# A change to a kernel

A Trainium2 kernel in raw Bass. Each change is traced through the code before it is run; then its result is given, and at the end why.

## The inputs

From the reference program:

~~~python
D_MODEL = 1024
BATCH = 1
SEQ = 512
DEPTH = 1
HEAD_DIM = 64
N_HEADS_NSA = 8
N_KV_NSA = 2
G_NSA = N_HEADS_NSA // N_KV_NSA
N_HEADS_SWA = 8
N_KV_SWA = 2
G_SWA = N_HEADS_SWA // N_KV_SWA
D_NSA = N_HEADS_NSA * HEAD_DIM
D_SWA = N_HEADS_SWA * HEAD_DIM
D_MIX = D_NSA + D_SWA
N_HEADS_TOTAL = N_HEADS_NSA + N_HEADS_SWA
KV_NSA = N_KV_NSA * HEAD_DIM
KV_SWA = N_KV_SWA * HEAD_DIM
N_NSA_BRANCHES = 3
IN_SPLITS = (D_NSA,) + (KV_NSA,) * (2 * N_NSA_BRANCHES) + (N_HEADS_NSA * N_NSA_BRANCHES, D_SWA, KV_SWA, KV_SWA)
N_IN = sum(IN_SPLITS)
CMP_LEN = 32
CMP_STRIDE = 16
CMP_HIDDEN = 256
SEL_LEN = 64
SEL_TOPK = 16
SEL_CHUNK = 64
NSA_WINDOW = 512
SWA_WINDOW = 128
BLOCK_Q = 128
N_EXPERTS = 16
N_GROUPS = 4
EXPERTS_PER_GROUP = N_EXPERTS // N_GROUPS
TOP_K = 2
D_EXPERT = 512
EPS = 1e-6
NEG_INF = -1e30
ATTN_SCALE = HEAD_DIM ** -0.5
kernel_name = 'hybrid_nsa_swa_sink_grouped_moe_adaln'
~~~

The reference program's inputs, by name, type and shape:

~~~text
x: float32 [1, 512, 1024]
c: float32 [1, 1024]
w_router: float32 [1024, 16]
ada_w: float32 [1, 1024, 6144]
ada_b: float32 [1, 6144]
norm1_g: float32 [1, 1024]
norm2_g: float32 [1, 1024]
w_in: float32 [1, 1024, 2072]
w_out: float32 [1, 1024, 1024]
nsa_q_gain: float32 [1, 64]
nsa_k_gain: float32 [1, 3, 64]
cmp_pos_k: float32 [1, 32, 64]
cmp_pos_v: float32 [1, 32, 64]
cmp_w1_k: float32 [1, 2048, 256]
cmp_w2_k: float32 [1, 256, 64]
cmp_w1_v: float32 [1, 2048, 256]
cmp_w2_v: float32 [1, 256, 64]
swa_q_gain: float32 [1, 64]
swa_k_gain: float32 [1, 64]
swa_sinks: float32 [1, 8]
beta_nsa: float32 [1, 512]
beta_swa: float32 [1, 512]
moe_w1: float32 [1, 16, 1024, 512]
moe_w3: float32 [1, 16, 1024, 512]
moe_w2: float32 [1, 16, 512, 1024]
~~~

## The kernel

This version passes the check below. Parts that the changes do not touch are left out, as marked.

~~~python
from contextlib import ExitStack
import concourse.bass as bass
from concourse import mybir
ALU = mybir.AluOpType
ACT = mybir.ActivationFunctionType
AX = mybir.AxisListType
F32 = mybir.dt.float32
BF16 = mybir.dt.bfloat16
I32 = mybir.dt.int32
U32 = mybir.dt.uint32
P = 128
T, D = 512, 1024
TT = T // P
KD = D // P
DH = 64
HN, HS, KV = 8, 8, 2
GQ = HN // KV
AUG = DH + 2
CMP_LEN, CMP_STRIDE, CMP_HID = 32, 16, 256
NC = (T - CMP_LEN) // CMP_STRIDE + 1
SWA_WINDOW = 128
NE, NG, EPG, DE = 16, 4, 4, 512
EPS = 1e-6
NEG = -1e30
C_QN, C_KC, C_VC, C_KSL, C_VSL, C_KW, C_VW, C_GATE, C_QS, C_KS, C_VS = (
# ... lines 26 to 29 left out
MAXB = (2 * T) // P + NE - 1
def decoder_layer(nc, x, c, w_router, ada_w, ada_b, norm1_g, norm2_g, w_in, w_out, nsa_q_gain, nsa_k_gain,
                  cmp_pos_k, cmp_pos_v, cmp_w1_k, cmp_w2_k, cmp_w1_v, cmp_w2_v, swa_q_gain, swa_k_gain,
                  swa_sinks, beta_nsa, beta_swa, moe_w1, moe_w3, moe_w2, out, taps=None):
# ... lines 34 to 36 left out
    with ctx:
        def sb(name, shape, dt=F32):
            return ctx.enter_context(nc.sbuf_tensor(name, shape, dt))
        def sem(name):
            return ctx.enter_context(nc.semaphore(name))
        x_sb = sb("x_sb", [P, TT, D])
        norm_x = sb("norm_x", [P, TT, D])
        featT = sb("featT", [P, KD, T])
        ring = sb("ring", [P, 2, 12288])
# ... lines 46 to 48 left out
        gate2_row = sb("gate2_row", [P, D])
# ... lines 50 to 59 left out
        ident = sb("ident", [P, P])
# ... lines 61 to 65 left out
        mod_col = sb("mod_col", [P, 4 * KD])
# ... lines 67 to 69 left out
        junk = stage[:, 0, 0:D]
        hstat = sb("hstat", [P, TT, N_R])
        hrstd = sb("hrstd", [P, TT, N_R])
        att = stage[:, :, :].rearrange("p b n -> p (b n)")
        def view(at, *shape):
            n = 1
            for d in shape:
                n *= d
            v = att[:, at[0]:at[0] + n]
            at[0] += n
            if len(shape) == 2:
                v = v.rearrange("p (a b) -> p a b", a=shape[0])
            if len(shape) == 3:
                v = v.rearrange("p (a b c) -> p a b c", a=shape[0], b=shape[1])
            return v
        at = [0]
        qhat = view(at, 2, TT, AUG)
        qT = view(at, 2, T)
        probs = view(at, 4, T)
        probsT = view(at, 2, T)
        zT = probs.rearrange("p a b -> p (a b)")[:, 0:2 * T].rearrange("p (a b) -> p a b", a=2)
        kchat = view(at, KV, AUG)
        assert at[0] <= 6144
# ... lines 93 to 106 left out
        squares = norm_x[:, :, :].rearrange("p i (c n) -> p (i c) n", c=2)
        cmpmask = sb("cmpmask", [P, TT, NC])
        causal = sb("causal", [P, P], BF16)
        before = sb("before", [P, P], BF16)
        allmask = sb("allmask", [P, P], BF16)
        tpos = sb("tpos", [P, TT])
        tpos_i = sb("tpos_i", [P, TT], I32)
        cpos = sb("cpos", [P, 1])
        cpos_i = sb("cpos_i", [P, 1], I32)
# ... lines 116 to 119 left out
        sums = sb("sums", [P, 4, 2])
        fac = sb("fac", [P, 4, 2])
        esink = sb("esink", [P, 4, 2])
        kcss = sb("kcss", [P, 4])
        cmp_w1 = ring[:, 0, 0:CMP_LEN * CMP_HID].rearrange("p (l n) -> p l n", l=CMP_LEN)
# ... lines 125 to 132 stand in the diff
        aff, first, second, gate, cand, aff2 = [view(at, TT, NE) for _ in range(6)]
        top1, top2, gscore, gsel, gcand = [view(at, TT, NG) for _ in range(5)]
        orstd = view(at, 2 * TT)
# ... lines 136 to 142 stand in the diff
        S2 = [ctx.enter_context(nc.psum_tensor(f"score{i}", [P, 2, 512], F32)) for i in range(2)]
        banks = [S2[0][:, 0, :], S2[0][:, 1, :], S2[1][:, 0, :], S2[1][:, 1, :]]
        banks += [ctx.enter_context(nc.psum_tensor(f"bank{i}", [P, 512], F32))[:, :] for i in range(4, 8)]
        s_small = sem("s_small")
        s_x = sem("s_x")
# ... lines 148 to 179 left out
        s_out = sem("s_out")
# ... lines 181 to 255 left out
        r_xh = sem("r_xh")
        r_tr = sem("r_tr")
        r_ev_a = sem("r_ev_a")
        r_ev_v = sem("r_ev_v")
        r_lg = sem("r_lg")
        r_lm = sem("r_lm")
# ... lines 262 to 275 stand in the diff
        ada_t = ada_w[0].rearrange("(k p) n -> k p n", p=P)
        win_t = w_in[0].rearrange("(k p) n -> p k n", p=P)
        def REST(eng, body, last=GQ):
            with eng.Fori(1, last) as i:
                body(i, False)
        KSRC = [(C_KSL, R_KSL, 2), (C_KW, R_KW, 3), (C_KS, R_KS, 5)]
        V_COL = {0: C_VSL, 1: C_VW, 2: C_VS}
        def swap_kv(cols, swapped):
            if swapped:
                return cols.rearrange("p (v s d) -> p s v d", v=KV, s=2)
            return cols.rearrange("p (s v d) -> p s v d", v=KV, s=2)
# ... lines 287 to 292 stand in the diff
            sp.dma_start(vrow[0:8, :], c.rearrange("a (r n) -> (a r) n", n=P)).then_inc(s_small, 16)
            sp.dma_start(vrow[8:16, :], norm1_g.rearrange("a (r n) -> (a r) n", n=P)).then_inc(s_small, 16)
            sp.dma_start(vrow[16:24, :], norm2_g.rearrange("a (r n) -> (a r) n", n=P)).then_inc(s_small, 16)
            for b in range(2):
                half = slice(b * GQ * DH, (b + 1) * GQ * DH)
                sp.dma_start(vrow[24:28, b * DH:(b + 1) * DH], beta_nsa[0, half].rearrange("(i d) -> i d", d=DH)).then_inc(s_small, 16)
                sp.dma_start(vrow[28:32, b * DH:(b + 1) * DH], beta_swa[0, half].rearrange("(i d) -> i d", d=DH)).then_inc(s_small, 16)
            sp.dma_start(pos_row[:, 0:DH], cmp_pos_k[0]).then_inc(s_small, 16)
            sp.dma_start(pos_row[:, DH:P], cmp_pos_v[0]).then_inc(s_small, 16)
            def load_ada(n):
                g, k = n // KD, n % KD
                if n >= 3:
                    sp.wait_ge(s_ada_used, n - 2)
                sp.dma_start(stage[:, n % 3, :], ada_t[k, :, g * 2048:(g + 1) * 2048]).then_inc(s_ada_w[n % 3], 16)
            for n in range(3):
                load_ada(n)
            sp.dma_start(x_sb[:], x_t).then_inc(s_x, 16)
            for n in range(3, KD):
                load_ada(n)
            for g, (c0, w) in enumerate(W_GROUPS[:3]):
                sp.dma_start(w_stage[:, g, :, 0:w], win_t[:, :, c0:c0 + w]).then_inc(s_win[g], 16)
            for n in range(KD, 3 * KD):
                load_ada(n)
            sp.wait_ge(s_pj, 5 * TT)
            for n, (w1, w2) in enumerate(((cmp_w1_k, cmp_w2_k), (cmp_w1_v, cmp_w2_v))):
# ... lines 318 to 323 stand in the diff
                    rows = w_out[0, g * 512 + b * 256:g * 512 + (b + 1) * 256, :]
                    sp.dma_start(w_out_sb[b * DH:(b + 1) * DH, 4 * g:4 * g + 4, :], rows.rearrange("(i d) n -> d i n", d=DH)).then_inc(s_wo, 16)
            def load_expert(e, b):
                for m, w in enumerate((moe_w1, moe_w3, moe_w2)):
                    sp.dma_start(exp_w[b][m], w[0, bass.ds(e, 1)].rearrange("a (k p) n -> p (a k) n", p=P)).then_inc(e_w[b], 16)
            sp.wait_ge(w_pv, 16)
# ... lines 330 to 347 stand in the diff
                step.n += 1
                ins.then_inc(s_act, 1)
                act.wait_ge(s_act, step.n)
            step.n = 0
            gains = [nsa_q_gain[0:1], nsa_k_gain[0, 0:1], nsa_k_gain[0, 1:2], nsa_k_gain[0, 2:3], swa_q_gain[0:1], swa_k_gain[0:1]]
            for n, g in enumerate(gains):
                act.dma_start(gain_row[n:n + 1, 0:DH], g).then_inc(s_small, 16)
            act.dma_start(sinks[:], swa_sinks.broadcast_to([P, HS])).then_inc(s_sinks, 16)
# ... lines 356 to 359 left out
            nc.scalar.activation(cond_e[:], vcol[:, 0:8], ACT.Exp, scale=-1.0).then_inc(s_ce, 1)
            act.wait_ge(s_x, 16)
            for i in range(TT):
                nc.scalar.activation(norm_x[:, i, :], x_sb[:, i, :], ACT.Square, accum_out=ssq[:, i:i + 1]).then_inc(s_ssq, 1)
            act.wait_ge(s_modc, 1)
            for k in range(1, KD, 2):
                act.wait_ge(s_tr, k + 1)
                nc.scalar.activation(featT[:, k, :], banks[k % 4][:], ACT.Identity, scale=mod_col[:, k:k + 1],
                                     bias=mod_col[:, 8 + k:9 + k]).then_inc(s_u_a, 1)
            for g, (c0, n) in enumerate(W_GROUPS):
                for i in range(1, TT, 2):
                    act.wait_ge(s_pj, g * TT + i + 1)
                    lo = 0
                    if g == 1:
                        lo = 2 * P
                        nc.scalar.activation(swap_kv(proj[:, i, C_KC:C_KC + lo], True), swap_kv(banks[4 + i][:, 0:lo], False), ACT.Copy)
                    nc.scalar.activation(proj[:, i, c0 + lo:c0 + n], banks[4 + i][:, lo:n], ACT.Copy).then_inc(s_pje_a, 1)
                act.wait_ge(s_pje_v, 2 * (g + 1))
                act.wait_ge(s_pje_a, 2 * (g + 1))
                at0, c1, w1 = [(0, C_QN, 512), (0, C_KSL, 128), (512, C_KW, 128), (2048, C_QS, 512), (1024, C_KS, 128)][g]
                if g == 1:
                    act.wait_ge(s_hred, 1)
                nc.scalar.activation(sqf[:, at0:at0 + TT * w1].rearrange("p (i n) -> p i n", i=TT), proj[:, :, c1:c1 + w1],
# ... lines 383 to 387 left out
            nc.scalar.activation(gates[:], proj[:, :, C_GATE:C_GATE + 3 * HN], ACT.Exp, scale=-1.0).then_inc(s_gexp, 1)
            for n in range(6):
                act.wait_ge(s_kt, n + 1)
                nc.scalar.activation(kT[0:AUG, n, :], banks[n % 2][0:AUG, :], ACT.Copy,
                                     scale=gain_col[:, KSRC[n // 2][2]:KSRC[n // 2][2] + 1]).then_inc(s_kT, 1)
            for n in range(2):
                act.wait_ge(s_zt, n + 1)
                nc.scalar.activation(zT[:, n, :], banks[2 + n][:], ACT.Copy).then_inc(s_zT, 1)
# ... lines 396 to 404 left out
            nc.scalar.activation(kcT[0:AUG, :, :], banks[6][0:AUG, 0:KV * NC].rearrange("p (a n) -> p a n", a=KV), ACT.Copy,
                                 scale=gain_col[:, 1:2]).then_inc(s_kcT, 1)
            def queries_T(i, b, qt, qT_sem, gain):
                act.wait_ge(qt, 2 * i + b + 1)
                nc.scalar.activation(qT[0:AUG, b, :], banks[7][0:AUG, :], ACT.Copy, scale=gain_col[:, gain:gain + 1]).then_inc(qT_sem, 1)
            def out_T(i, chunk, beta, sem):
                nc.scalar.activation(squares[:, bass.ds(i + chunk, 1), :].rearrange("p a n -> p (a n)"), banks[6][:], ACT.Square)
                nc.scalar.activation(featT[:, bass.ds(i + chunk, 1), :].rearrange("p a n -> p (a n)"), banks[6][:], ACT.Copy,
                                     scale=vcol[:, bass.ds(i + beta, 1)]).then_inc(sem, 1)
            def pT_out(g, q, fresh):
# ... lines 415 to 418 left out
                nc.scalar.activation(probsT[:, 1, 0:w], banks[5][:, 0:w], ACT.Copy).then_inc(n_pT_a, 1)
            def nsa(i, first):
                queries_T(i, 0, n_qt, n_qT, 0)
                queries_T(i, 1, n_qt, n_qT, 0)
                for u in range(8):
# ... lines 424 to 433 left out
                    for r in range(2):
                        ins = nc.scalar.activation(probs[:, 2 * b + r, 0:w], S2[b][:, r, 0:w], ACT.Exp,
                                                   bias=nmax[:, b, r:r + 1], accum_out=sums[:, b, r:r + 1])
# ... lines 437 to 441 left out
                    if u in (5, 6):
                        act.wait_ge(n_pct, 2 * i + u - 4)
                        nc.scalar.activation(pcT[0:NC, :], banks[7][0:NC, :], ACT.Copy).then_inc(n_pcT, 1)
# ... lines 445 to 450 left out
            def swa_evac(g, fresh):
# ... lines 452 to 454 left out
                nc.scalar.activation(probsT[:, 1, :], banks[5][:], ACT.Copy).then_inc(w_pT_a, 1)
            def swa(i, first):
                queries_T(i, 0, w_qt, w_qT, 4)
                queries_T(i, 1, w_qt, w_qT, 4)
                for u in range(4):
# ... lines 460 to 462 left out
                    for q in range(2):
                        nc.scalar.activation(probs[:, u, q * 2 * P:(q + 1) * 2 * P], banks[u][:, q * 2 * P:(q + 1) * 2 * P],
                                                   ACT.Exp, bias=nmax[:, u, q:q + 1], accum_out=sums[:, u, q:q + 1])
                    nc.scalar.activation(esink[:, u, :], nmax[:, u, 0:2], ACT.Exp,
                                         bias=sinks[:, bass.ds(i + GQ * (u % 2), 1)]).then_inc(w_p, 1)
# ... lines 468 to 477 left out
            def scaled(j):
# ... lines 479 to 481 left out
                nc.scalar.activation(o_tmp[:, j % 2, :], banks[2 * (j % 2)], ACT.Copy, scale=orstd[:, j // 2:j // 2 + 1]).then_inc(o_a, 1)
            def squares2(i):
                act.wait_ge(o_x, 2 * i + 2)
                nc.scalar.activation(junk2, x_sb[:, i, :], ACT.Square, accum_out=ssq2[:, i:i + 1]).then_inc(r_sq, 1)
                act.wait_ge(r_sq, i + 1)
            def u2_out(i):
                act.wait_ge(r_tr, i + 1)
                for k in range(4):
                    m = nc.scalar.activation(featT[:, 4 + k, i * P:(i + 1) * P], banks[5 + 2 * (i % 2)][:, k * P:(k + 1) * P],
                                             ACT.Identity, scale=mod_col[:, 20 + k:21 + k], bias=mod_col[:, 28 + k:29 + k])
# ... lines 492 to 496 left out
                if j % 2 == 1 and j >= 5:
                    u2_out((j - 5) // 2)
            squares2(3)
            u2_out(2)
# ... lines 501 to 518 stand in the diff
            nc.gpsimd.memset(acc[:, 0, :], 0.0).then_inc(s_acc0, 1)
            nc.gpsimd.memset(acc[:, 1, :], 0.0).then_inc(s_acc0, 1)
            nc.gpsimd.memset(ones[:], 1.0).then_inc(s_gp, 1)
            nc.gpsimd.memset(gain_row[:, DH:AUG], 1.0).then_inc(s_const, 1)
            nc.gpsimd.memset(minus_half[:], -0.5).then_inc(s_gp, 1)
            pool.wait_ge(s_gp, 3)
            nc.gpsimd.affine_select(out=ident[:], in_=ident[:], compare_op=ALU.not_equal, fill=1.0, base=0,
                                    pattern=[[-1, P]], channel_multiplier=1).then_inc(s_const, 1)
            pool.wait_ge(s_const, 2)
            nc.gpsimd.tensor_copy(identb[:], ident[:]).then_inc(s_const, 1)
# ... lines 529 to 534 left out
            nc.gpsimd.iota(tpos_i[:], pattern=[[P, TT]], base=0, channel_multiplier=1)
            nc.gpsimd.iota(cpos_i[:], pattern=[[0, 1]], base=CMP_LEN - 1, channel_multiplier=CMP_STRIDE).then_inc(s_poolc, 1)
            pool.wait_ge(s_poolc, 1)
            nc.gpsimd.affine_select(out=causal[:], in_=causal[:], compare_op=ALU.is_ge, fill=NEG, base=0,
                                    pattern=[[-1, P]], channel_multiplier=1)
            nc.gpsimd.affine_select(out=before[:], in_=before[:], compare_op=ALU.is_gt, fill=NEG, base=0,
                                    pattern=[[1, P]], channel_multiplier=-1)
            nc.gpsimd.affine_select(out=cmpmask[:], in_=cmpmask[:], compare_op=ALU.is_ge, fill=NEG, base=1 - CMP_LEN,
                                    pattern=[[P, TT], [-CMP_STRIDE, NC]], channel_multiplier=1)
            nc.gpsimd.affine_select(out=rowok[:], in_=rowok[:], compare_op=ALU.is_ge, fill=0.0, base=1 - CMP_LEN,
                                    pattern=[[P, TT]], channel_multiplier=1)
# ... lines 546 to 548 left out
            for h in range(HN + HS):
                slope = (slopes_nsa + slopes_swa)[h]
                nc.gpsimd.memset(augq[:, h, :, 0], slope)
                ins = nc.gpsimd.tensor_scalar(augq[:, h, :, 1], tpos[:], -slope, None, ALU.mult)
# ... lines 553 to 562 left out
            pool.wait_ge(s_hms, 1)
            nc.gpsimd.tensor_tensor(hrstd[:].rearrange("p i r -> p (i r)"), hrstd[:].rearrange("p i r -> p (i r)"),
                                    minus_half[:], ALU.pow).then_inc(s_hrs, 1)
            pool.wait_ge(s_kcms, 1)
            nc.gpsimd.tensor_tensor(kcss[0:NC, 0:2], kcss[0:NC, 0:2], minus_half[0:NC, 0:2], ALU.pow).then_inc(s_kcrs, 1)
# ... lines 568 to 578 stand in the diff
                step.n += 1
                ins.then_inc(s_dve, 1)
                dve.wait_ge(s_dve, step.n)
            step.n = 0
            dve.wait_ge(s_small_t, 1)
# ... lines 584 to 587 left out
            step(nc.vector.tensor_scalar(cond_e[:], cond_e[:], 1.0, None, ALU.add))
            step(nc.vector.reciprocal(cond_e[:], cond_e[:]))
            step(nc.vector.tensor_tensor(cond[:], cond_e[:], vcol[:, 0:8], ALU.mult))
            def ada(n):
                g, k = n // KD, n % KD
# ... lines 593 to 600 left out
                nc.vector.scalar_tensor_tensor(out=acc[:, g % 2, :], in0=stage[:, n % 3, :], scalar=cond[:, k:k + 1],
                                               in1=acc[:, g % 2, :], op0=ALU.mult, op1=ALU.add).then_inc(s_ada_used, 1)
# ... lines 603 to 605 left out
            nc.vector.tensor_scalar(rstd[:], ssq[:], 1.0 / D, EPS, ALU.mult, ALU.add).then_inc(s_ms, 1)
            dve.wait_ge(s_rs, 1)
            for i in range(TT):
                nc.vector.tensor_scalar(norm_x[:, i, :], x_sb[:, i, :], rstd[:, i:i + 1], None, ALU.mult).then_inc(s_nx, 1)
            for n in range(4, KD):
                ada(n)
            dve.wait_ge(s_mod, 1)
            nc.vector.scalar_tensor_tensor(out=mod_col[:, 0:8], in0=banks[7][:, 8:16], scalar=1.0, in1=vcol[:, 8:16],
                                           op0=ALU.add, op1=ALU.mult)
            nc.vector.tensor_copy(mod_col[:, 8:16], banks[7][:, 0:8]).then_inc(s_modc, 1)
            dve.wait_ge(s_modc, 1)
            for k in range(0, KD, 2):
                dve.wait_ge(s_tr, k + 1)
                nc.vector.tensor_scalar(featT[:, k, :], banks[k % 4][:], mod_col[:, k:k + 1], mod_col[:, 8 + k:9 + k],
                                        ALU.mult, ALU.add).then_inc(s_u_v, 1)
            n = KD
            for g, (c0, w) in enumerate(W_GROUPS):
                for i in range(0, TT, 2):
                    dve.wait_ge(s_pj, g * TT + i + 1)
                    lo = 0
                    if g == 1:
                        lo = 2 * P
                        nc.vector.tensor_copy(swap_kv(proj[:, i, C_KC:C_KC + lo], True), swap_kv(banks[4 + i][:, 0:lo], False))
                    nc.vector.tensor_copy(proj[:, i, c0 + lo:c0 + w], banks[4 + i][:, lo:w]).then_inc(s_pje_v, 1)
                    if i == 0 and g > 0:
                        dve.wait_ge(s_sq, g)
                        at0, r0, nh = [(0, R_QN, 8), (0, R_KSL, 2), (512, R_KW, 2), (2048, R_QS, 8)][g - 1]
                        nc.vector.tensor_reduce(hstat[:, :, r0:r0 + nh], sq_heads(at0, nh), AX.X, ALU.add).then_inc(s_hred, 1)
                    for _ in range(2):
                        if n < 3 * KD:
                            ada(n)
                            n += 1
                            if n == 2 * KD:
# ... lines 639 to 641 left out
                                nc.vector.tensor_copy(mod_col[:, 24:32], banks[2][:, 0:8]).then_inc(s_modc, 1)
                            if n == 3 * KD:
# ... lines 644 to 646 left out
                                nc.vector.scalar_tensor_tensor(
                                    out=mod_col[:, 16:24], in0=banks[2][:, 0:8], scalar=1.0, in1=vcol[:, 16:24],
                                    op0=ALU.add, op1=ALU.mult).then_inc(s_modc, 1)
            dve.wait_ge(s_sq, 5)
            nc.vector.tensor_reduce(hstat[:, :, R_KS:R_KS + 2], sq_heads(1024, 2), AX.X, ALU.add).then_inc(s_hred, 1)
            dve.wait_ge(s_hred, 5)
            nc.vector.tensor_scalar(hrstd[:], hstat[:], 1.0 / DH, EPS, ALU.mult, ALU.add).then_inc(s_hms, 1)
# ... lines 654 to 661 left out
            g4 = gates[:].rearrange("p i (h b) -> p i h b", b=3)
            step(nc.vector.tensor_tensor(g4[:, :, :, 0], g4[:, :, :, 0], rowok[:].unsqueeze(2).broadcast_to([P, TT, HN]), ALU.mult))
            dve.wait_ge(s_hrs, 1)
            for n in range(6):
# ... lines 666 to 669 left out
                nc.vector.tensor_tensor(khat[:, n % 2, :, 0:DH], proj[:, :, c0 + v * DH:c0 + (v + 1) * DH],
                                        hrstd[:, :, r0 + v:r0 + v + 1].broadcast_to([P, TT, DH]), ALU.mult).then_inc(s_khat, 1)
            dve.wait_ge(s_zT, 2)
            for v in range(KV):
                win = zT[:, v, 0:NC * CMP_STRIDE].rearrange("p (n l) -> p l n", l=CMP_STRIDE)
                win2 = zT[:, v, CMP_STRIDE:CMP_STRIDE + NC * CMP_STRIDE].rearrange("p (n l) -> p l n", l=CMP_STRIDE)
                for half, w in ((0, win), (1, win2)):
                    lo = half * CMP_STRIDE
                    ins = nc.vector.tensor_tensor(blk[:, lo:lo + CMP_STRIDE, v * NC:(v + 1) * NC], w,
# ... lines 679 to 686 left out
            nc.vector.tensor_scalar(kcss[0:NC, 0:2], kcss[0:NC, 0:2], 1.0 / DH, EPS, ALU.mult, ALU.add).then_inc(s_kcms, 1)
# ... lines 688 to 699 left out
            def chain(ins, sem, base):
                chain.n += 1
                ins.then_inc(sem, 1)
                dve.wait_ge(sem, base + chain.n)
# ... lines 704 to 720 left out
            PER_NSA, PER_SWA = 22, 12
            def nsa(i, first):
                chain.n = 0
                base = PER_NSA * i
                for u in range(8):
                    b, q = u % 2, u // 2
                    w = P * (q + 1)
                    if u == 2:
# ... lines 729 to 733 left out
                        nc.vector.tensor_tensor(scm[:].rearrange("p b i n -> p (b i) n"), scm[:].rearrange("p b i n -> p (b i) n"),
                                                cmax[:].rearrange("p b i -> p (b i)").unsqueeze(2).broadcast_to([P, 2 * TT, NC]),
                                                ALU.add).then_inc(n_scx, 1)
                    dve.wait_ge(n_s, 8 * i + u + 1)
                    nc.vector.tensor_reduce(nmax[:, b, 0:2], S2[b][:, :, 0:w], AX.X, ALU.max, negate=True).then_inc(n_m, 1)
# ... lines 739 to 742 left out
                    if u == 4:
# ... lines 744 to 746 left out
                        for c2 in range(2):
                            ins = nc.vector.tensor_tensor(cfac[:, c2, :], cfac[:, c2, :], gate_cols(i, c2, 0, 1).rearrange(
                                "p i a -> p (i a)"), ALU.mult)
                        chain(ins, n_chain, base)
                        nc.vector.tensor_tensor(ecm[:].rearrange("p b i n -> p (b i) n"), ecm[:].rearrange("p b i n -> p (b i) n"),
                                                cfac[:].rearrange("p b i -> p (b i)").unsqueeze(2).broadcast_to([P, 2 * TT, NC]),
                                                ALU.mult).then_inc(n_ew, 1)
# ... lines 754 to 778 left out
            def swa_evac(g, u, fresh):
# ... lines 780 to 782 left out
                lo = P if u < 2 else 0
                nc.vector.tensor_copy(probsT[:, 0, lo:512], banks[4][:, lo:512]).then_inc(w_pT_v, 1)
            def swa(i, first):
                chain.n = 0
                base = PER_SWA * i
                for u in range(4):
# ... lines 789 to 792 left out
                    nc.vector.tensor_scalar(nmax[:, u, 0:2], nmax[:, u, 0:2], sinks[:, bass.ds(i + GQ * b, 1)], -1.0,
                                            ALU.max, ALU.mult).then_inc(w_m, 1)
# ... lines 795 to 811 left out
            for n in range(1, 4):
                nc.vector.tensor_tensor(squares[:, 4, :], squares[:, 4, :], squares[:, 4 + n, :], ALU.add).then_inc(o_sq, 1)
                dve.wait_ge(o_sq, 2 * n - 1)
                nc.vector.tensor_tensor(squares[:, 0, :], squares[:, 0, :], squares[:, n, :], ALU.add).then_inc(o_sq, 1)
                dve.wait_ge(o_sq, 2 * n)
            dve.wait_ge(o_ssq, 1)
            nc.vector.tensor_scalar(orstd, banks[7][:, 0:2 * TT], 1.0 / 512, EPS, ALU.mult, ALU.add).then_inc(o_ms, 1)
            dve.wait_ge(o_rs, 1)
            chain.n = 0
            def residual1(j):
                i, h = j // 2, slice((j % 2) * 512, (j % 2 + 1) * 512)
                dve.wait_ge(o_a, j + 1)
                t = o_tmp[:, j % 2, :]
                chain(nc.vector.scalar_tensor_tensor(out=t, in0=banks[2 * (j % 2) + 1], scalar=orstd[:, TT + i:TT + i + 1], in1=t,
                                                     op0=ALU.mult, op1=ALU.add), r_chain, 0)
                chain(nc.vector.tensor_tensor(t, t, gate1_row[:, h], ALU.mult), r_chain, 0)
                nc.vector.tensor_tensor(x_sb[:, i, h], x_sb[:, i, h], t, ALU.add).then_inc(o_x, 1)
            def norm2(i):
                dve.wait_ge(r_sq, i + 1)
                nc.vector.tensor_scalar(rstd2[:, i:i + 1], ssq2[:, i:i + 1], 1.0 / D, EPS, ALU.mult, ALU.add).then_inc(r_ms, 1)
                dve.wait_ge(r_rs, i + 1)
                dve.wait_ge(o_x, 2 * i + 2)
                nc.vector.tensor_scalar(norm_x[:, i, :], x_sb[:, i, :], rstd2[:, i:i + 1], None, ALU.mult).then_inc(r_xh, 1)
            def u2_out(i):
                dve.wait_ge(r_tr, i + 1)
                for k in range(4):
                    m = nc.vector.tensor_scalar(featT[:, k, i * P:(i + 1) * P], banks[4 + 2 * (i % 2)][:, k * P:(k + 1) * P],
                                                mod_col[:, 16 + k:17 + k], mod_col[:, 24 + k:25 + k], ALU.mult, ALU.add)
# ... lines 840 to 849 left out
            def ch(ins):
                chain(ins, r_chain, 0)
            def g4(v):
                return v.rearrange("p i (g e) -> p (i g) e", e=EPG)
            def flat(v):
                return v.rearrange("p i g -> p (i g)")
            def over(v, n):
                return v.unsqueeze(2).broadcast_to([P, v.shape[1], n])
            dve.wait_ge(r_lg, TT)
            dve.wait_ge(s_desc, 1)
            lg = banks[0][:, 0:TT * NE].rearrange("p (i e) -> p i e", i=TT)
            ch(nc.vector.tensor_reduce(lmax, lg, AX.X, ALU.max, negate=True))
            nc.vector.tensor_tensor(aff, lg, over(lmax, NE), ALU.add).then_inc(r_lm, 1)
            dve.wait_ge(r_ex, 1)
            ch(nc.vector.tensor_reduce(lsum, aff, AX.X, ALU.add))
            ch(nc.vector.reciprocal(lsum, lsum))
            ch(nc.vector.tensor_tensor(aff, aff, over(lsum, NE), ALU.mult))
            def first_max(onehot, scores, best, work, count):
                ch(nc.vector.tensor_reduce(best, scores, AX.X, ALU.max))
                ch(nc.vector.tensor_tensor(work, scores, over(best, EPG), ALU.is_equal))
                ch(nc.vector.tensor_tensor(work, work, descend.unsqueeze(1).broadcast_to([P, count, EPG]), ALU.mult))
                ch(nc.vector.tensor_reduce(flat(cmax4)[:, 0:count], work, AX.X, ALU.max))
                ch(nc.vector.tensor_tensor(onehot, work, over(flat(cmax4)[:, 0:count], EPG), ALU.is_equal))
            first_max(g4(first), g4(aff), flat(top1), g4(cand), TT * NG)
            ch(nc.vector.scalar_tensor_tensor(out=aff2, in0=first, scalar=-4.0, in1=aff, op0=ALU.mult, op1=ALU.add))
# ... lines 875 to 916 stand in the diff
            pe.wait_ge(s_small, N_SMALL)
            nc.tensor.transpose(banks[0][:, 0:32], vrow[0:32, :], ident[0:32, 0:32])
            nc.tensor.transpose(banks[1][0:AUG, 0:6], gain_row[:, :], ident[0:6, 0:6])
            nc.tensor.transpose(banks[2][:, 0:CMP_LEN], pos_row[:, :], ident[0:CMP_LEN, 0:CMP_LEN]).then_inc(s_small_t, 1)
            pe.wait_ge(s_cols, 1)
            pe.wait_ge(s_nx, TT)
            def x_transposes(k):
                if k >= 4:
                    pe.wait_ge(s_u_v if k % 2 == 0 else s_u_a, k // 2 - 1)
                for i in range(TT):
                    m = nc.tensor.transpose(banks[k % 4][:, i * P:(i + 1) * P], norm_x[:, i, k * P:(k + 1) * P], ident[:])
# ... lines 928 to 930 left out
            pe.wait_ge(s_ada_used, KD)
# ... lines 932 to 934 left out
            for k in range(4, KD):
                x_transposes(k)
            pe.wait_ge(s_u_v, KD // 2)
            pe.wait_ge(s_u_a, KD // 2)
            def project(g, i):
# ... lines 940 to 944 left out
                elif i == 3:
                    pe.wait_ge(s_modc, 1)
                for k in range(KD):
                    m = nc.tensor.matmul(banks[4 + i][:, 0:n], featT[:, k, i * P:(i + 1) * P], w_stage[:, g % 3, k, 0:n],
                                         start=(k == 0), stop=(k == KD - 1))
# ... lines 950 to 1144 left out
            def out_project(j):
                i, h = j // 2, slice((j % 2) * 512, (j % 2 + 1) * 512)
                if j >= 2:
                    pe.wait_ge(o_x, j - 1)
                for k in range(KD):
                    m = nc.tensor.matmul(banks[2 * (j % 2) + k // 4], featT[:, k, i * P:(i + 1) * P], w_out_sb[:, k, h],
                                         start=(k % 4 == 0), stop=(k % 4 == 3))
                m.then_inc(o_pj, 1)
            def x_hat_T(i):
                pe.wait_ge(r_xh, i + 1)
# ... lines 1155 to 1159 left out
                for k in range(KD):
                    m = nc.tensor.transpose(banks[4 + 2 * (i % 2) + k // 4][:, (k % 4) * P:(k % 4 + 1) * P], norm_x[:, i, k * P:(k + 1) * P],
                                            ident[:])
                m.then_inc(r_tr, 1)
            def logits(i):
                pe.wait_ge(r_ev_a, i + 1)
                pe.wait_ge(r_ev_v, i + 1)
                for k in range(KD):
                    m = nc.tensor.matmul(banks[0][:, i * NE:(i + 1) * NE], featT[:, k, i * P:(i + 1) * P], wr[:, k, :],
                                         start=(k == 0), stop=(k == KD - 1))
# ... lines 1170 to 1174 left out
            pe.wait_ge(s_wr, 16)
            pe.wait_ge(o_x, 2 * TT)
            logits(0)
            x_hat_T(2)
            logits(1)
# ... lines 1180 to 1212 stand in the diff
def kernel(**inputs):
    import numpy as _np
    import concourse.bacc as _bacc
    from concourse import mybir as _mybir
    from concourse.bass_utils import run_bass_kernel_spmd as _run
    nc = _bacc.Bacc("TRN2", target_bir_lowering=False, num_devices=1)
    arrays, args = {}, []
    for name in _INS:
        a = _np.ascontiguousarray(inputs[name])
        arrays[f"in_{name}"] = a
        args.append(nc.dram_tensor(f"in_{name}", a.shape, _mybir.dt.from_np(a.dtype), kind="ExternalInput").ap())
    args.append(nc.dram_tensor("out_dram", (1, T, D), F32, kind="ExternalOutput").ap())
# ... lines 1225 to 1227 left out
~~~

## The check

Each version is built for the chip and then run in the instruction-level simulator with its race detector on. The run must end, and the outputs must be finite and agree with the reference within bounds. A version can fail by a data race, a semaphore race, a deadlock, NaN or inf, wrong values, a read of memory that it has not written, or a refusal by the build. The simulator fills memory that was never written with NaN and refuses most reads of bytes that still belong to an earlier tile. The race detector takes semaphore waits and drains, with what follows from them, as order. Queue order serves between TensorE's matmuls and transposes, except in the row-tile case below; on another engine it does not order a compute instruction's write after an earlier compute instruction's read, whatever the distance. It also counts as data races, when nothing orders them, two engines on one PSUM bank and 32-partition quadrant, reads included; two matmuls from different row tiles of one tiling mode into one bank and quadrant; and two Pool instructions in which different Q7 cores both read or both write the same 16 partitions, the cores being counted from each operand's start partition. A wait on an engine's compute instruction covers its earlier compute instructions. Most reads of SBUF or PSUM bytes last written under another tensor's name are refused, padding included.

## Change 1, to the kernel above

~~~diff
--- before.py
+++ after.py
@@ -125,8 +125,10 @@
         cmp_w2 = ring[:, 0, 8192:8192 + 4 * DH].rearrange("p (a n) -> p a n", a=4)
         w_out_sb = ring[:, 0, 0:KD * D].rearrange("p (k n) -> p k n", k=KD)
         sqf = norm_x[:, :, :].rearrange("p i n -> p (i n)")
-        hT = att[:, 0:DE * TT].rearrange("p (f n) -> p f n", f=TT)
-        silu = att[:, 2048:3072].rearrange("p (b n) -> p b n", b=2)
+        silu = att[:, 0:DE]
+        hmid = att[:, DE:2 * DE]
+        hT = att[:, 2 * DE:3 * DE].rearrange("p (f n) -> p f n", f=DE // P)
+        gsm = att[:, 2048:2048 + (NE + 1) * NE].rearrange("p (e f) -> p e f", e=NE + 1)
         o_tmp = att[:, 3072:4096].rearrange("p (b n) -> p b n", b=2)
         junk2 = att[:, 4096:5120]
         at = [5120]
@@ -136,7 +138,24 @@
         ssq2, rstd2, lmax, lsum, gmax, wsum = [view(at, TT) for _ in range(6)]
         descend = view(at, EPG)
         cmax4 = view(at, TT, NG)
-        y = norm_x
+        tri16 = view(at, NE + 1, NE)
+        gsf = view(at, NE + 1)
+        nb = view(at, NE)
+        posf = view(at, 2 * TT)
+        wab = view(at, 2 * TT)
+        assert at[0] <= 6144
+        mcount = sb("mcount", [P, TT * NE], BF16)
+        tri_b = sb("tri_b", [P, P], BF16)
+        ones_b = sb("ones_b", [P, P], BF16)
+        zeros_f = sb("zeros_f", [P, 2 * P])
+        idx = sb("idx", [P, 2 * TT], U32)
+        block_start = sb("block_start", [1, NE + 1], I32)
+        blkbuf = featT[:, :, :].rearrange("p k n -> p (k n)")
+        xg = blkbuf[:, 0:D]
+        xgT = blkbuf[:, D:2 * D].rearrange("p (k n) -> p k n", k=KD)
+        y_sb = blkbuf[:, 2 * D:3 * D]
+        yab = ring[:, :, 0:TT * D].rearrange("p b (i n) -> p b i n", i=TT)
+        xs = nc.dram_tensor("expert_rows", ((MAXB + 2) * P, D), F32, kind="Internal").ap()
         wr = sb("wr", [P, KD, NE])
         exp_w = [[ring[:, b, m * 4096:(m + 1) * 4096].rearrange("p (k n) -> p k n", k=(KD, KD, DE // P)[m]) for m in range(3)]
                  for b in (1, 0)]
@@ -262,14 +281,30 @@
         r_ex = sem("r_ex")
         r_chain = sem("r_chain")
         r_gate = sem("r_gate")
-        e_pj = sem("e_pj")
-        e_si = sem("e_si")
-        e_h = sem("e_h")
-        e_py = sem("e_py")
-        e_ya = sem("e_ya")
         e_w0 = sem("e_w0")
         e_w1 = sem("e_w1")
         o_fin = sem("o_fin")
+        r_cnt = sem("r_cnt")
+        r_rank = sem("r_rank")
+        t_gs = sem("t_gs")
+        t_idx = sem("t_idx")
+        t_const = sem("t_const")
+        t_zero = sem("t_zero")
+        s_rows = sem("s_rows")
+        s_scat = sem("s_scat")
+        s_xg = sem("s_xg")
+        m_h1 = sem("m_h1")
+        m_h3 = sem("m_h3")
+        m_si = sem("m_si")
+        m_h = sem("m_h")
+        m_xt = sem("m_xt")
+        m_xa = sem("m_xa")
+        m_xv = sem("m_xv")
+        m_ht = sem("m_ht")
+        m_hT = sem("m_hT")
+        m_y = sem("m_y")
+        m_ye = sem("m_ye")
+        c_g = sem("c_g")
         e_w = [e_w0, e_w1]
         out_t = out[0].rearrange("(i p) d -> p i d", p=P)
         x_t = x[0].rearrange("(i p) d -> p i d", p=P)
@@ -287,6 +322,11 @@
         def sq_heads(at0, nh):
             return sqf[:, at0:at0 + TT * nh * DH].rearrange("p (i h d) -> p i h d", i=TT, h=nh)
         block = ctx.enter_context(nc.Block())
+        N_ZERO = MAXB + 2
+        def blocks_of(eng, e):
+            lo = eng.value_load(block_start[0:1, bass.ds(e, 1)], min_val=0, max_val=MAXB)
+            hi = eng.value_load(block_start[0:1, bass.ds(e + 1, 1)], min_val=1, max_val=MAXB)
+            return lo, hi
         N_SMALL = 16 * (9 + 6)
         @block.sync
         def _(sp):
@@ -318,6 +358,10 @@
                 sp.dma_start(cmp_w1[n * DH:(n + 1) * DH, :, :], w1[0].rearrange("(l d) n -> d l n", d=DH)).then_inc(s_cw, 16)
                 sp.dma_start(cmp_w2[:, 2 * n:2 * n + 2, :], w2[0].rearrange("(b p) n -> p b n", p=P)).then_inc(s_cw, 16)
             sp.dma_start(wr[:], w_router.rearrange("(k p) n -> p k n", p=P)).then_inc(s_wr, 16)
+            sp.wait_ge(t_zero, 1)
+            for g in range(N_ZERO):
+                sp.dma_start(xs[g * P:(g + 1) * P, :].rearrange("p (a n) -> p a n", n=2 * P),
+                             zeros_f[:].unsqueeze(1).broadcast_to([P, D // (2 * P), 2 * P])).then_inc(s_rows, 16)
             sp.wait_ge(s_kcv, 1)
             for g in range(2):
                 for b in range(2):
@@ -330,18 +374,21 @@
             load_expert(0, 0)
             sp.wait_ge(o_pj, 2 * TT)
             load_expert(1, 1)
-            with sp.Fori(1, NE // 2) as n:
+            sp.wait_ge(t_gs, 1)
+            def store_outputs(e):
+                with sp.Fori(*blocks_of(sp, e)) as g:
+                    sp.wait_ge(m_ye, g + 1)
+                    sp.dma_start(xs[bass.ds(g * P, P), :], y_sb).then_inc(s_rows, 16)
+            with sp.Fori(0, NE // 2 - 1) as n:
                 for b in range(2):
-                    sp.wait_ge(e_py, n * 16 + (8 * b - 8))
-                    load_expert(n * 2 + b, b)
-            for i in range(2 * TT):
+                    store_outputs(n * 2 + b)
+                    load_expert(n * 2 + (b + 2), b)
+            for b in range(2):
+                store_outputs(NE - 2 + b)
+            for i in range(TT):
                 sp.wait_ge(o_fin, i + 1)
-                sp.dma_start(out_t[:, i // 2, (i % 2) * 512:(i % 2 + 1) * 512], y[:, i // 2, (i % 2) * 512:(i % 2 + 1) * 512]).then_inc(s_out, 16)
-            sp.wait_ge(s_out, 16 * 2 * TT)
-            if taps:
-                sp.dma_start(taps['t_x2'].rearrange("(i p) n -> p i n", p=P), x_sb[:]).then_inc(s_out, 16)
-                sp.dma_start(taps['t_aff'].rearrange("(i p) n -> p i n", p=P), aff).then_inc(s_out, 16)
-                sp.wait_ge(s_out, 16 * 2 * TT + 32)
+                sp.dma_start(out_t[:, i, :], x_sb[:, i, :]).then_inc(s_out, 16)
+            sp.wait_ge(s_out, 16 * TT)
         @block.scalar
         def _(act):
             def step(ins):
@@ -501,18 +548,30 @@
             u2_out(3)
             act.wait_ge(r_lm, 1)
             nc.scalar.activation(aff, aff, ACT.Exp).then_inc(r_ex, 1)
-            def hidden(e, f, first):
-                act.wait_ge(e_pj, e * 4 + (f + 1))
-                if not (first and f < 2):
-                    act.wait_ge(e_h, e * 4 + (f - 1))
-                nc.scalar.activation(silu[:, f % 2, :], banks[2 * (f % 2)], ACT.Silu).then_inc(e_si, 1)
-            for b in range(2):
-                for f in range(4):
-                    hidden(b, f, b == 0)
-            with act.Fori(1, NE // 2) as n:
-                for b in range(2):
-                    for f in range(4):
-                        hidden(n * 2 + b, f, False)
+            def xg_load(g):
+                act.dma_start(xg, xs[bass.ds(g * P, P), :]).then_inc(s_xg, 16)
+            def xg_T(g):
+                for k in range(4):
+                    m = nc.scalar.activation(xgT[:, 4 + k, :], banks[5][:, k * P:(k + 1) * P], ACT.Identity,
+                                             scale=mod_col[:, 20 + k:21 + k], bias=mod_col[:, 28 + k:29 + k])
+                m.then_inc(m_xa, 1)
+            act.wait_ge(s_scat, 16 * 2 * TT)
+            xg_load(0)
+            act.wait_ge(m_xt, 1)
+            xg_T(0)
+            xg_load(1)
+            def expert(e):
+                with act.Fori(*blocks_of(act, e)) as g:
+                    act.wait_ge(m_h1, g + 1)
+                    nc.scalar.activation(silu, banks[0], ACT.Silu).then_inc(m_si, 1)
+                    act.wait_ge(m_ht, g + 1)
+                    nc.scalar.activation(hT, banks[6].rearrange("p (f n) -> p f n", f=DE // P), ACT.Copy).then_inc(m_hT, 1)
+                    act.wait_ge(m_xt, g + 2)
+                    xg_T(g + 1)
+                    xg_load(g + 2)
+            act.wait_ge(t_gs, 1)
+            with act.Fori(0, NE) as e:
+                expert(e)
         @block.gpsimd
         def _(pool):
             nc.gpsimd.memset(ident[:], 0.0).then_inc(s_gp, 1)
@@ -568,11 +627,34 @@
             for k in range(EPG):
                 ins = nc.gpsimd.memset(descend[:, k:k + 1], float(EPG - k))
             ins.then_inc(s_desc, 1)
+            nc.gpsimd.memset(zeros_f[:], 0.0).then_inc(t_zero, 1)
+            nc.gpsimd.memset(ones_b[:], 1.0)
+            nc.gpsimd.memset(tri_b[:], 1.0)
+            nc.gpsimd.memset(tri16, 1.0).then_inc(t_const, 1)
+            pool.wait_ge(t_const, 1)
+            nc.gpsimd.affine_select(out=tri_b[:], in_=tri_b[:], compare_op=ALU.is_gt, fill=0.0, base=0,
+                                    pattern=[[1, P]], channel_multiplier=-1)
+            nc.gpsimd.affine_select(out=tri16, in_=tri16, compare_op=ALU.is_gt, fill=0.0, base=0,
+                                    pattern=[[1, NE + 1], [-1, NE]], channel_multiplier=0).then_inc(t_const, 1)
             pool.wait_ge(o_ms, 1)
             nc.gpsimd.tensor_tensor(orstd, orstd, minus_half[:, 0:2 * TT], ALU.pow).then_inc(o_rs, 1)
             for i in range(TT):
                 pool.wait_ge(r_ms, i + 1)
                 nc.gpsimd.tensor_tensor(rstd2[:, i:i + 1], rstd2[:, i:i + 1], minus_half[:, 0:1], ALU.pow).then_inc(r_rs, 1)
+            pool.wait_ge(s_rows, 16 * N_ZERO)
+            pool.wait_ge(t_idx, 1)
+            pool.wait_ge(r_xh, TT)
+            for n in range(2 * TT):
+                pool.indirect_dma_start(out=xs, out_offset=bass.IndirectOffsetOnAxis(ap=idx[:, n:n + 1], axis=0),
+                                        in_=norm_x[:, n % TT, :], in_offset=None).then_inc(s_scat, 16)
+            total = pool.value_load(block_start[0:1, NE:NE + 1], min_val=NE, max_val=MAXB)
+            pool.wait_ge(s_rows, total * 16 + 16 * N_ZERO)
+            nc.gpsimd.memset(descend, 0.0)
+            for i in range(TT):
+                for b in range(2):
+                    pool.indirect_dma_start(out=yab[:, b, i, :], out_offset=None, in_=xs,
+                                            in_offset=bass.IndirectOffsetOnAxis(ap=idx[:, b * TT + i:b * TT + i + 1], axis=0)
+                                            ).then_inc(c_g, 16)
         @block.vector
         def _(dve):
             def step(ins):
@@ -875,42 +957,58 @@
             first_max(g4(second), g4(aff2), flat(top2), g4(cand), TT * NG)
             ch(nc.vector.tensor_tensor(gscore, top1, top2, ALU.add))
             first_max(gsel, gscore, gmax, gcand, TT)
-            ch(nc.vector.tensor_tensor(gcand, gscore, gsel, ALU.mult))
-            ch(nc.vector.tensor_reduce(wsum, gcand, AX.X, ALU.add))
+            for b, t in enumerate((top1, top2)):
+                ch(nc.vector.tensor_tensor(t, t, gsel, ALU.mult))
+                ch(nc.vector.tensor_reduce(wab[:, b * TT:(b + 1) * TT], t, AX.X, ALU.add))
+            ch(nc.vector.tensor_tensor(wsum, wab[:, 0:TT], wab[:, TT:2 * TT], ALU.add))
             ch(nc.vector.reciprocal(wsum, wsum))
-            ch(nc.vector.tensor_tensor(top1, top1, gsel, ALU.mult))
-            ch(nc.vector.tensor_tensor(top2, top2, gsel, ALU.mult))
-            ch(nc.vector.tensor_tensor(g4(first), g4(first), over(flat(top1), EPG), ALU.mult))
-            ch(nc.vector.tensor_tensor(g4(second), g4(second), over(flat(top2), EPG), ALU.mult))
-            ch(nc.vector.tensor_tensor(gate, first, second, ALU.add))
-            ch(nc.vector.tensor_tensor(gate, gate, over(wsum, NE), ALU.mult))
-            def expert(e, first):
-                for f in range(4):
-                    dve.wait_ge(e_si, e * 4 + (f + 1))
-                    if f == 0 and not first:
-                        dve.wait_ge(e_py, e * 8)
-                    nc.vector.tensor_tensor(hT[:, f, :], silu[:, f % 2, :], banks[2 * (f % 2) + 1], ALU.mult).then_inc(e_h, 1)
-                for j in range(8):
-                    i, h = j // 2, slice((j % 2) * 512, (j % 2 + 1) * 512)
-                    dve.wait_ge(e_py, e * 8 + (j + 1))
-                    b = banks[4 + j % 4]
-                    g = gate[:, i, bass.ds(e, 1)]
-                    if first:
-                        nc.vector.tensor_scalar(y[:, i, h], b, g, None, ALU.mult).then_inc(e_ya, 1)
-                    else:
-                        dve.wait_ge(e_ya, e * 8 + (j - 7))
-                        nc.vector.scalar_tensor_tensor(out=y[:, i, h], in0=b, scalar=g, in1=y[:, i, h], op0=ALU.mult,
-                                                       op1=ALU.add).then_inc(e_ya, 1)
-            expert(0, True)
-            expert(1, False)
-            with dve.Fori(1, NE // 2) as n:
-                for b in range(2):
-                    expert(n * 2 + b, False)
-            for j in range(2 * TT):
-                i, h = j // 2, slice((j % 2) * 512, (j % 2 + 1) * 512)
-                dve.wait_ge(e_ya, 8 * NE - 7 + j)
-                ch(nc.vector.tensor_tensor(y[:, i, h], y[:, i, h], gate2_row[:, h], ALU.mult))
-                nc.vector.tensor_tensor(y[:, i, h], y[:, i, h], x_sb[:, i, h], ALU.add).then_inc(o_fin, 1)
+            for b in range(2):
+                ch(nc.vector.tensor_tensor(wab[:, b * TT:(b + 1) * TT], wab[:, b * TT:(b + 1) * TT], wsum, ALU.mult))
+            ch(nc.vector.tensor_tensor(g4(first), g4(first), over(flat(gsel), EPG), ALU.mult))
+            ch(nc.vector.tensor_tensor(g4(second), g4(second), over(flat(gsel), EPG), ALU.mult))
+            nc.vector.tensor_tensor(mcount[:], flat(first), flat(second), ALU.add).then_inc(r_cnt, 1)
+            dve.wait_ge(r_rank, 1)
+            dve.wait_ge(t_const, 2)
+            tot = banks[1][:, TT * NE:TT * NE + NE]
+            ch(nc.vector.tensor_scalar(nb, tot, float(P), 1.0, ALU.is_gt, ALU.add))
+            for m in (2, 3):
+                ch(nc.vector.scalar_tensor_tensor(out=nb, in0=tot, scalar=float(m * P), in1=nb, op0=ALU.is_gt, op1=ALU.add))
+            ch(nc.vector.tensor_tensor(gsm, tri16, nb.unsqueeze(1).broadcast_to([P, NE + 1, NE]), ALU.mult))
+            ch(nc.vector.tensor_reduce(gsf, gsm, AX.X, ALU.add))
+            nc.vector.tensor_copy(block_start[:], gsf[0:1, :]).then_inc(t_gs, 1)
+            ch(nc.vector.scalar_tensor_tensor(out=aff2, in0=gsf[:, 0:NE].unsqueeze(1).broadcast_to([P, TT, NE]), scalar=float(P),
+                                              in1=banks[1][:, 0:TT * NE].rearrange("p (i e) -> p i e", i=TT), op0=ALU.mult, op1=ALU.add))
+            for b, t in enumerate((first, second)):
+                ch(nc.vector.tensor_tensor(t, t, aff2, ALU.mult))
+                ch(nc.vector.tensor_reduce(posf[:, b * TT:(b + 1) * TT], t, AX.X, ALU.add))
+            nc.vector.tensor_copy(idx[:], posf).then_inc(t_idx, 1)
+            def xg_T(g):
+                dve.wait_ge(m_xt, g + 1)
+                for k in range(4):
+                    m = nc.vector.tensor_scalar(xgT[:, k, :], banks[4][:, k * P:(k + 1) * P], mod_col[:, 16 + k:17 + k],
+                                                mod_col[:, 24 + k:25 + k], ALU.mult, ALU.add)
+                m.then_inc(m_xv, 1)
+            def expert(e):
+                with dve.Fori(*blocks_of(dve, e)) as g:
+                    dve.wait_ge(m_h3, g + 1)
+                    dve.wait_ge(m_si, g + 1)
+                    nc.vector.tensor_tensor(hmid, silu, banks[1], ALU.mult).then_inc(m_h, 1)
+                    xg_T(g + 1)
+                    dve.wait_ge(s_rows, g * 16 + 16 * N_ZERO)
+                    for n in range(2):
+                        dve.wait_ge(m_y, g * 2 + (n + 1))
+                        m = nc.vector.tensor_tensor(y_sb[:, n * 512:(n + 1) * 512], banks[2 + n], gate2_row[:, n * 512:(n + 1) * 512], ALU.mult)
+                    m.then_inc(m_ye, 1)
+            xg_T(0)
+            dve.wait_ge(t_gs, 1)
+            with dve.Fori(0, NE) as e:
+                expert(e)
+            for i in range(TT):
+                dve.wait_ge(c_g, 16 * 2 * TT)
+                ch(nc.vector.scalar_tensor_tensor(out=x_sb[:, i, :], in0=yab[:, 0, i, :], scalar=wab[:, i:i + 1], in1=x_sb[:, i, :],
+                                                  op0=ALU.mult, op1=ALU.add))
+                nc.vector.scalar_tensor_tensor(out=x_sb[:, i, :], in0=yab[:, 1, i, :], scalar=wab[:, TT + i:TT + i + 1],
+                                               in1=x_sb[:, i, :], op0=ALU.mult, op1=ALU.add).then_inc(o_fin, 1)
         @block.tensor
         def _(pe):
             pe.wait_ge(s_const, 3)
@@ -1180,33 +1278,48 @@
             x_hat_T(3)
             logits(2)
             logits(3)
-            def expert(e, b, n, first):
-                pe.wait_ge(e_w[b], 48 if n is None else n * 48 + 48)
+            pe.wait_ge(r_cnt, 1)
+            pe.wait_ge(t_const, 2)
+            for i in range(TT + 1):
+                o = slice(i * NE, (i + 1) * NE)
+                for j in range(i):
+                    m = nc.tensor.matmul(banks[1][:, o], ones_b[:], mcount[:, j * NE:(j + 1) * NE], start=(j == 0),
+                                         stop=(i == TT and j == TT - 1))
+                if i < TT:
+                    m = nc.tensor.matmul(banks[1][:, o], tri_b[:], mcount[:, o], start=(i == 0), stop=True)
+            m.then_inc(r_rank, 1)
+            def xg_T(g):
+                pe.wait_ge(s_xg, g * 16 + 16)
+                for k in range(KD):
+                    m = nc.tensor.transpose(banks[4 + k // 4][:, (k % 4) * P:(k % 4 + 1) * P], xg[:, k * P:(k + 1) * P], ident[:])
+                m.then_inc(m_xt, 1)
+            def expert(e, b, n):
                 w1, w3, w2 = exp_w[b]
-                for f in range(4):
-                    if not (first and f < 2):
-                        pe.wait_ge(e_h, e * 4 + (f - 1))
-                    elif f == 0:
-                        pe.wait_ge(r_ex, 1)
-                    for m, w in enumerate((w1, w3)):
+                lo, hi = blocks_of(pe, e)
+                pe.wait_ge(e_w[b], n * 48 + 48)
+                with pe.Fori(lo, hi) as g:
+                    pe.wait_ge(m_xa, g + 1)
+                    pe.wait_ge(m_xv, g + 1)
+                    for m, (w, done) in enumerate(((w1, m_h1), (w3, m_h3))):
                         for k in range(KD):
-                            mm = nc.tensor.matmul(banks[2 * (f % 2) + m], w[:, k, f * P:(f + 1) * P], featT[:, k, :],
-                                                  start=(k == 0), stop=(k == KD - 1))
-                    mm.then_inc(e_pj, 1)
-                for j in range(8):
-                    i, h = j // 2, slice((j % 2) * 512, (j % 2 + 1) * 512)
-                    if j == 0:
-                        pe.wait_ge(e_h, e * 4 + 4)
-                    if not (first and j < 4):
-                        pe.wait_ge(e_ya, e * 8 + (j - 3))
-                    for f in range(4):
-                        mm = nc.tensor.matmul(banks[4 + j % 4], hT[:, f, i * P:(i + 1) * P], w2[:, f, h], start=(f == 0), stop=(f == 3))
-                    mm.then_inc(e_py, 1)
-            expert(0, 0, None, True)
-            expert(1, 1, None, False)
-            with pe.Fori(1, NE // 2) as n:
+                            mm = nc.tensor.matmul(banks[m], xgT[:, k, :], w[:, k, :], start=(k == 0), stop=(k == KD - 1))
+                        mm.then_inc(done, 1)
+                    xg_T(g + 1)
+                    pe.wait_ge(m_h, g + 1)
+                    for f in range(DE // P):
+                        mm = nc.tensor.transpose(banks[6][:, f * P:(f + 1) * P], hmid[:, f * P:(f + 1) * P], ident[:])
+                    mm.then_inc(m_ht, 1)
+                    pe.wait_ge(m_hT, g + 1)
+                    for n in range(2):
+                        for f in range(DE // P):
+                            mm = nc.tensor.matmul(banks[2 + n], hT[:, f, :], w2[:, f, n * 512:(n + 1) * 512], start=(f == 0),
+                                                  stop=(f == DE // P - 1))
+                        mm.then_inc(m_y, 1)
+            xg_T(0)
+            pe.wait_ge(t_gs, 1)
+            with pe.Fori(0, NE // 2) as n:
                 for b in range(2):
-                    expert(n * 2 + b, b, n, False)
+                    expert(n * 2 + b, b, n)
 _INS = ['x', 'c', 'w_router', 'ada_w', 'ada_b', 'norm1_g', 'norm2_g', 'w_in', 'w_out', 'nsa_q_gain', 'nsa_k_gain',
         'cmp_pos_k', 'cmp_pos_v', 'cmp_w1_k', 'cmp_w2_k', 'cmp_w1_v', 'cmp_w2_v', 'swa_q_gain', 'swa_k_gain',
         'swa_sinks', 'beta_nsa', 'beta_swa', 'moe_w1', 'moe_w3', 'moe_w2']
~~~

### Trace

1. The hunks in order.
   - Views: `silu`, `hmid`, `hT` and `gsm` are recut from `att`. `tri16`, `gsf`, `nb`, `posf` and `wab` are added. `y` goes.
   - New tensors: `mcount`, `tri_b`, `ones_b`, `zeros_f`, `idx`, `block_start` and DRAM `xs`. `xg`, `xgT` and `y_sb` lie in `featT`, and `yab` in `ring`.
   - Semaphores: five `e_*` go and about twenty arrive.
   - `blocks_of` loads runtime loop bounds.
   - SP: zero-fills `xs`, stores expert blocks, reloads weights, writes `x_sb` out.
   - ACT: block loads, half of `xgT`, Silu, `hT`.
   - Pool: constants, scatter, gather.
   - DVE: weights, ranks, positions, the block loop, the final sum.
   - PE: rank matmuls in bank 1; the block loop uses banks 0 to 6.

2. View space. 5120 + 384 + 80 + 8 + 24 + 4 + 16 = 5636, where `tri16` starts. Adding 272 + 17 + 16 + 8 + 8 gives 5957, below 6144. `gsm` spans 2048 to 2320, clear of `o_tmp` at 3072. New SBUF tensors add under 2 KiB per partition, and the whole total cannot be formed from the printed lines.

3. Is `tri16` memset while `att` is still a weight stage? Slot 2 covers 4096 to 6143. Pool waits `s_kcms` first, which DVE increments after all 24 `ada` calls. The printed attention views end at 528 + 1024 + 2048 + 1024 + 132 = 4756. `junk2` ends at 5120. No printed view meets it; lines 93 to 106 are left out.

4. Constants. `tri_b` keeps 1 where j - p > 0, the exclusive prefix. `tri16` keeps 1 where e - f > 0. Both follow `pool.wait_ge(t_const, 1)`, and PE and DVE wait for `t_const` 2. `ones_b` is an earlier Pool instruction, so the wait covers it.

5. Rank matmuls. Column group 0 is `tri_b` with start. Group 1 is `ones_b` with start, then `tri_b` without. Group 4 is four `ones_b` matmuls with start on j = 0. The Trainium skill's PSUM page says a start clears the bits of the whole bank but no data. Does that damage a neighbouring group? Each group finishes before the next opens, so its sums stay. Bank 1's former reader is `residual1`, covered by `pe.wait_ge(o_x, 2 * TT)`.

6. Counts. `nb` = 1 + (tot > 128) + (tot > 256) + (tot > 384), from 1 to 4, right for at most 512 tokens. The total is at most floor((1024 + 16·127)/128) = 23 = `MAXB`. An empty expert still owns one block, so `hi` ≥ 1 and every expert loop runs. Row = 128·gs + rank, below 2944. `first` and `second` become one-hot per token after the `gsel` product. They name different experts, so all 1024 rows are distinct. `wab` holds top·gsel / wsum, the former gate. The small DVE operations whose results later DVE compute instructions read pass through `ch`.

7. Operands. `nb` and `aff2` each take one PSUM input with the other in SBUF. `mcount` is a bf16 elementwise add of 0/1 values, not a reduction. Pool's new compute instructions touch SBUF only. `idx` is a uint32 copy of exact integers. These are legal.

8. `block_start` readers. SP, ACT, DVE and PE wait `t_gs`. Pool waits `t_idx`, a later DVE instruction, which covers it. The tensor is written once.

9. `xs` start. SP waits `t_zero`, then issues 25 DMAs, making `s_rows` 400. Can SP and Pool wait on each other? Pool reaches `t_zero` after `s_kcms`, and `cmp_w1` and `cmp_w2` are issued before SP's wait. Pool scatters after `s_rows` 400, `t_idx` and `r_xh` 4. ACT loads after `s_scat` 128, the full count of eight DMAs. The scatters are mutually unordered but hit distinct rows by step 6.

10. Load protocol. `xg_load(0)` gives `s_xg` 16. PE transposes into banks 4 and 5, `m_xt` 1. ACT and DVE evacuate, `m_xa` and `m_xv` 1. `xg_load(1)` follows `m_xt` 1, so `xg` is free, and only one load is in flight. `featT`'s logits readers precede `t_idx` through `r_rank`.

11. Trip g = 0. PE waits `m_xa` 1 and `m_xv` 1. Could bank 1 still be read for `aff2`, since `t_gs` precedes that read? `m_xv` 1 is a later DVE instruction, so it covers the read. PE fills banks 0 and 1, then runs `xg_T(1)` with `s_xg` 32, from the load issued before the loop. ACT does Silu. DVE waits `m_h3` 1 and `m_si` 1, then writes `hmid`, `m_h` 1. PE transposes into bank 6, `m_ht` 1; ACT writes `hT`; PE fills banks 2 and 3, `m_y` 1 and 2. DVE first does `xg_T(1)` on `m_xt` 2, then waits `s_rows` 400 and writes `y_sb`, `m_ye` 1. ACT does its half on `m_xt` 2 and loads block 2. No cycle appears.

12. Trip g = 5, reuse.
    - `xgT` is overwritten after `m_xt` 7, a PE instruction behind trip 5's matmuls.
    - Banks 4 and 5: PE waited `m_xa` 6 and `m_xv` 6 at the top.
    - Bank 0: PE waited `m_h` 5 last trip, behind `m_si` 5.
    - `silu`: `m_h1` 6 follows that same wait.
    - `hmid`: `m_h3` 6 follows trip 4's transposes.
    - Bank 6: PE passed `m_hT` 5.
    - `hT`: `m_ht` 6 follows trip 4's matmuls.
    - Banks 2 and 3: PE waits `m_h` 6, behind DVE's trip 4 reads.
    - `y_sb`: DVE waits `s_rows` 480, five stores landed; store 5 cannot be issued earlier.

    DVE reads bank 4 while ACT reads bank 5, so no bank is shared.

13. Store against load. Store g overwrites block g, whose load completed before `m_xt` g+1 and hence before `m_ye` g+1. Loads in flight are blocks g+1 or g+2. With g ≤ 22 the last load is block 24, inside 25 blocks and zero-filled.

14. Weights. `Fori(0, 7)` reloads experts 2 to 15, each after `store_outputs(e)`, whose last `m_ye` follows that expert's `w2` matmuls. PE expects 48(n+1) on `e_w[b]`, at most 384: eight experts of 48. Only one expert's load is open per semaphore.

15. Gather. Pool waits `s_rows` ≥ 400 + 16·total, all stores. The last store follows the last `m_y`, so the `ring` reads are over and every weight load was waited on by PE. Is `memset(descend, 0.0)` racing with `first_max`? `t_idx` lies behind those reads. DVE waits `c_g` 128, all eight gathers, then updates `x_sb` with a chained wait. SP stores after `o_fin` i+1. The final block load is never waited on, but nothing later touches `xg`.

16. Shapes. `xgT[:, k, :]` is [128,128] against `w[:, k, :]` [128,512], and `hT[:, f, :]` is [128,128] against a 512-wide slice of `w2`. Each output is one bank. The gate2 factor is applied before storing and `wab` after, equal to the former order up to rounding.

17. Nothing printed fails. The riskiest access is the in-place store of block g into `xs` beside running loads and the later gather. It closes on `sp.wait_ge(m_ye, g + 1)` and `pool.wait_ge(s_rows, total * 16 + 16 * N_ZERO)`. What remains is the treatment of the unordered scatters, the unseen views of `att`, and total space. The forecast is a pass.

Verdict before the run: it passes the check (chance of passing: 77 in 100).

### Result

The version failed with a semaphore race.

~~~text
SemaphoreRace: The program ends on core 0 but no engine of the core is ordered after these semaphore increments. Wait for each on core 0 before the program ends (a plain Pool drain also waits for Pool's own DMAs):
  semaphore $234 s_xg: Activation (I-861) (incremented it to 288)
~~~

## Trying a fix

Step 15 names the unwaited final load and dismisses it. `s_xg` 288 counts 18 loads, so `total` is 16. PE's last wait is 272, on the trip `g` = 15, and `xg_load(17)` stays uncovered. A repair must wait for `16 * (total + 2)`; ACT, its issuer, can do so after its loop.

~~~diff
--- before.py
+++ after.py
@@ -573,4 +573,6 @@
             with act.Fori(0, NE) as e:
                 expert(e)
+            total = act.value_load(block_start[0:1, NE:NE + 1], min_val=NE, max_val=MAXB)
+            act.wait_ge(s_xg, total * 16 + 32)
         @block.gpsimd
         def _(pool):
~~~

ACT issues two loads before its loop and one in each of `total` trips, so the new wait is for exactly the final count, at most 400. ACT already waited `t_gs` before reading `block_start`. The loads that it counts have all been issued by this point, so no cycle arises. The form matches Pool's wait on `s_rows`. The remaining risk is a register limit on ACT or a wrong value that the semaphore race hid. Chance of passing: 90 in 100.

The patched version passed the check.

The run confirms that the added ACT wait for the full count suffices and that no second fault was hidden; the patched version was not run on a chip. It cures the fault and gives up no overlap, since ACT has no printed work left. "A repair must wait" is too strong: not issuing the surplus load would also do. No other DMA in the printed lines of the changed version is left without a wait that counts it.

## Why change 1 failed

The deciding rule comes from the message: every DMA's increment must have an engine ordered after it before the program ends. Before the change, PE waited for all expert weight loads and SP for `s_out`; expert weights were loaded ahead there too, but each of those loads was counted by a later wait. The Trainium skill's DMA page says that a DMA semaphore must be 0 at first use. Harm on a chip from an increment landing after the end stays unclear (not run).

The trace in hindsight. Step 15 went wrong. It noted that "The final block load is never waited on, but nothing later touches `xg`" and closed there. That treats the load as a data hazard only and assumes that an unread destination makes its completion irrelevant. The increment itself needed a waiter. Step 10 introduced the two-ahead loading and step 13 named the last load, yet neither compared the loads issued with the loads awaited, which differ by one for every total.

Step 13 also misstates the loads in flight beside store g. Load g+1 has already landed, because DVE passes `m_xt` g+2 before `m_ye` g+1. After `m_ye` g+1 DVE goes on to the next `m_h`, and ACT can then reach `xg_load(g + 3)` before the store lands, because DVE waits on `s_rows` only afterwards. The blocks are still distinct, so that step's conclusion holds.

Step 17's "Nothing printed fails" carries step 15's slip into the verdict: the unwaited load stands in the printed lines.

To carry over. When a change adds a prefetching DMA loop, compare the total increments on its semaphore with the highest value that any engine waits for. A last load whose data nobody needs is safe if it is not issued, or if it is waited for before the program ends; for Pool's own DMAs a plain Pool drain also serves, by the message.
